# A change to a kernel

A Trainium2 kernel in raw Bass. Each change is traced through the code before it is run; then its result is given, and at the end why.

## The inputs

From the reference program:

~~~python
D_MODEL = 1024
BATCH = 1
SEQ = 256
DEPTH = 1
CHUNK = 64
SG_BLOCK = 128
A_WIDTH = 1024
A_GROUPS = 8
A_GROUP_DIM = A_WIDTH // A_GROUPS
B_WIDTH = 1024
B_GROUPS = 8
CONV_WIDTH = 3
D_FF = 4 * D_MODEL
N_BRANCHES = 2
EPS = 1e-6
IN_COLS = 2 * A_WIDTH + 3 * B_WIDTH + N_BRANCHES * D_MODEL
D_MIX = D_MODEL
D_MLSTM = D_MIX // 2
D_MOBA = D_MIX - D_MLSTM
MLSTM_HEADS = 4
MLSTM_HEAD_DIM = D_MLSTM // MLSTM_HEADS
MLSTM_CHUNK = 64
CONV_WIDTH_2 = 4
MOBA_HEADS = 8
MOBA_HEAD_DIM = D_MOBA // MOBA_HEADS
MOBA_BLOCK = 256
MOBA_TOPK = 3
MOBA_Q_CHUNK = 32
N_GROUPS = 4
EXPERTS_PER_GROUP = 8
N_EXPERTS = N_GROUPS * EXPERTS_PER_GROUP
EXPERT_TOPK = 2
D_EXPERT = 512
MOE_ROW_BLOCK = 256
IN_COLS_2 = 4 * D_MLSTM + 2 * MLSTM_HEADS + 3 * D_MOBA
_drawn_inputs = setup_inputs
def setup_inputs(seed=0):
    out = dict(first_inputs(seed))
    for name, value in second_inputs(seed + 1).items():
        if name != "x":
            out[name + "_2"] = value
    return out
def setup_inputs(seed=0):
    import zlib
    import numpy as np
    out = dict(_drawn_inputs(seed))
    spreads = {}
    factors = {'b_gate': 8.0,
     'b_ada_2': 2.906,
     'g_norm1_2': 8.0,
     'b_conv_2': 8.0,
     'g_mlstm_head_2': 8.0,
     'g_norm2_2': 5.031,
     'b_router_group_2': 8.0,
     'b_router_expert_2': 8.0,
     'g_final_2': 2.86}
    for name, (base, spread) in spreads.items():
        noise = np.random.default_rng([zlib.crc32(name.encode()), seed]).standard_normal(out[name].shape)
        drawn = base * np.exp(spread * noise) if base else spread * noise
        out[name] = __import__('jax').numpy.asarray(drawn.astype(out[name].dtype))
    for name, factor in factors.items():
        out[name] = (out[name] * factor).astype(out[name].dtype)
    return out
~~~

## The kernel

This version passes the check below. Parts that the changes do not touch are left out, as marked.

~~~python
import numpy as np
import concourse.bass as bass
from concourse import mybir
DT = mybir.dt
# ... lines 5 to 10 stand in the diff
EPS = 1e-6
D = 1024
BIG = 1.0e30
FAR = 4096.0
NE = 32
SLOTS = 64
NOV = 8
RAW = 6
RING = 3
# ... lines 20 to 41 left out
TURNED = {"x": 0, "a": 4, "z": 8, "b": 12, "m": 16, "f": 20, "x2": 24, "mix": 28, "x3": 30}
SPLIT = {"h": 0, "a": 8, "c": 12, "m": 16, "f": 20, "n": 28, "mx": 36}
X_AT = {"1": 0, "2": 4, "3": 8, "4": 12}
ST_AT = {"1": 0, "2": 2}
# ... lines 46 to 52 stand in the diff
OUT = {"ml0": 1, "av0": 2, "av1": 3, "ml1": 4}
ROWS = {4: 1, 5: 2}
class Half:
    def __init__(self, i, kind, src, chunks, info, nth, raw, before):
        self.i, self.kind, self.src, self.chunks, self.info = i, kind, src, chunks, info
        self.nth = nth
        self.raw, self.before = raw, before
# ... lines 60 to 66 left out
class Kit:
    def __init__(self, nc, A, out):
        self.A, self.out, self.nc = A, out, nc
        self.S = Sems(nc)
        self.bank = [nc.alloc_psum_tensor(f"bank{i}", [128, 512], F32) for i in range(8)]
# ... lines 72 to 74 left out
        def slot(name, k, shape, dt=F32, off=0):
            n = int(np.prod(shape[1:])) * 4
            assert off + n <= 8192, name
            return nc.alloc_sbuf_tensor_at(name, shape, dt, offset=slots + 8192 * k + off)
        def small(name, shape, dt=F32):
            n = (int(np.prod(shape[1:])) * 4 + 31) // 32 * 32
            t = nc.alloc_sbuf_tensor_at(name, shape, dt, offset=rest[0])
            rest[0] += n
            assert rest[0] <= 229360, name
            return t
        self.raw = [nc.alloc_sbuf_tensor_at(f"raw{i}", [128, 2048], F32, offset=base + 8192 * i) for i in range(RAW)]
        self.whi = [nc.alloc_sbuf_tensor_at(f"whi{i}", [128, 2048], F32R, offset=base + 8192 * (RAW + i))
                    for i in range(RING)]
        self.wlo = [nc.alloc_sbuf_tensor_at(f"wlo{i}", [128, 2048], F32R, offset=base + 8192 * (RAW + RING + i))
                    for i in range(RING)]
        self.cst = small("cst", [128, NCST])
        self.vec = small("vec", [128, NVEC])
        self.st = small("st", [128, 128])
        self.tab = small("tab", [128, 6, 2, 32])
        self.ovf = small("ovf", [128, 32], I32)
        self.sc = small("silu_c", [128, 8])
        self.ada_cols = small("ada_cols", [128, 32])
        self.a1 = small("a1", [128, 8])
        self.a2c = small("a2c", [128, 8])
        self.acol = small("acol", [128, 2, 4])
# ... lines 100 to 105 stand in the diff
        self.ow = small("ow", [128, 2, NOV])
        self.x = slot("x", 0, [128, 2, 1024])
        self.hh = slot("hh", 1, [128, 8, 256], F32R)
# ... lines 109 to 121 left out
        self.gate1b = slot("gate1b", 11, [128, 1024])
# ... lines 123 to 164 left out
        self.mix = slot("mix", 10, [128, 2, 1024])
        self.junk1 = slot("junk1", 1, [128, 128], F32, 4096)
        self.ghb = slot("ghb", 1, [128, 512], F32, 4608)
# ... lines 168 to 177 stand in the diff
        self.th = nc.alloc_sbuf_tensor_at("th", [128, 2, 1024], F32R, offset=base + 8192 * RAW)
        self.tl = nc.alloc_sbuf_tensor_at("tl", [128, 2, 1024], F32R, offset=base + 8192 * (RAW + RING))
        self.XT = nc.alloc_sbuf_tensor_at("XT", [128, 5, 8, SLOTS], F32, offset=slots)
# ... lines 181 to 195 left out
    def C(self, n, lo=0, hi=None, rows=slice(0, 128)):
        return self.cst[rows, CST[n] + lo:CST[n] + (CW[n] if hi is None else hi)]
    def V(self, n, k, rows=slice(0, 128)):
        return self.vec[rows, VEC[n] + k:VEC[n] + k + 1]
    def stat(self, k, n=1):
        return self.st[:, k:k + n]
    def order_weights(self):
        A, self.halves, self.of, n_ada = self.A, [], {"mm": [], "ada": []}, [0]
        self.piece_of, self.in_raw = {}, {}
        def add(kind, src, chunks, info=None):
# ... lines 206 to 253 left out
        part = {"gu": A["w_expert_gate_up_2"], "d": A["w_expert_down_2"]}
# ... lines 255 to 267 left out
    def expert_buffers(self, slot, base):
        S, n_mm = self.S, len(self.mm)
        self.ebuf = []
        def buffer(tensor, sem, before, *freed):
            self.ebuf.append((tensor, S[sem], before, freed))
# ... lines 273 to 278 stand in the diff
                    buffer(slot(f"es{k}", k, [128, 2048]), f"es{k}", 0, ("out_mm", OUT["ml1"]))
            else:
                h = self.in_raw[r]
                buffer(self.raw[r], f"raw{r}", h.loaded, ("lo", h.nth + 1))
        buffer(slot("es10", 10, [128, 2048]), "es10", 0, ("turned", TURNED["mix"] + 2))
        assert (n_mm - RING) % RING == 0
        for n in range(n_mm - RING + 1, n_mm):
            for k, side in enumerate(("whi", "wlo")):
                w = (n % RING) + RING * k
                t = self.nc.alloc_sbuf_tensor_at(f"e_{side}{n % RING}", [128, 2048], F32, offset=base + 8192 * (RAW + w))
# ... lines 289 to 295 stand in the diff
    def landed(self, h, c):
        return (self.S[f"first{c // 2}"], 16) if h.i == 0 else (self.S[f"raw{h.raw}"], h.loaded)
    def hidden(self, j):
# ... lines 299 to 305 left out
    def weights(self, i):
        return self.ebuf[i % len(self.ebuf)][0]
    def loaded(self, i):
        _, sem, before, _ = self.ebuf[i % len(self.ebuf)]
        return sem, before + 16 * (i // len(self.ebuf) + 1)
    def place_psum(self):
        S, self.at, self.before = self.S, {}, {}
        freed = [None] * 8
        def use(name, *places):
            self.at[name] = [self.bank[b] for b, _, _ in places]
            self.before[name] = [freed[b] for b, _, _ in places if freed[b] is not None]
            for b, sem, value in places:
                freed[b] = (S[sem], value)
# ... lines 319 to 401 left out
        use("av0", (2, "x_lo", SPLIT["mx"] + 1))
        use("av1", (3, "x_lo", SPLIT["mx"] + 2))
        use("ml1", (5, "mnum", 3), (4, "mnum", 4))
        use("shift", (0, "router", ROUTER["br"]))
# ... lines 406 to 418 stand in the diff
        def block_uses(base, n):
            p0 = base // 4
            for q in range(4):
                use(f"gat{p0}_{q}", ((2, 3, 1, 2)[q], f"xt{q % 2}", 4 * p0 + q // 2 * 2 + 2))
# ... lines 423 to 439 left out
def pe_program(e, K):
    S, raw, whi, wlo, bank, C = K.S, K.raw, K.whi, K.wlo, K.bank, K.C
    def free(use):
        for sem, value in K.before[use]:
            e.wait_ge(sem, value)
    def turn(use, src, k):
# ... lines 446 to 451 left out
        m.then_inc(S["turned"], 1)
# ... lines 453 to 464 left out
    def part(side, n, c):
        if n in PIECED and c < 3:
            e.wait_ge(S[f"{side}_p"], 3 * PIECED.index(n) + c + 1)
        elif n in PIECED or c == 0:
            e.wait_ge(S[side], n + 1)
    def dense_half(n, xh, xl, hf, banks, start, stop, ready=None, each=None):
        s = n % RING
        for c in range(4):
            k = 4 * hf + c
            part("hi", n, c)
            if ready:
                e.wait_ge(S["x_hi"], ready(k))
            for t in range(2):
                o = banks[t][:, :]
                a_h, a_l = xh[:, k, 128 * t:128 * t + 128], xl[:, k, 128 * t:128 * t + 128]
                r_h, r_l = whi[s][:, 512 * c:512 * c + 512], wlo[s][:, 512 * c:512 * c + 512]
                e.matmul(o, a_h, r_h, start=start and c == 0, stop=False)
                if t == 0:
                    part("lo", n, c)
                e.matmul(o, a_h, r_l, start=False, stop=False)
                if ready and t == 0:
                    e.wait_ge(S["x_lo"], ready(k))
                m = e.matmul(o, a_l, r_h, start=False, stop=stop and c == 3)
            if each and c < 2:
                each(c)
        m.then_inc(S["used"], 1)
    def dense(use, n, xh, xl, ready=None, mid=None):
# ... lines 492 to 496 left out
    def dense_turned(use, n, xh, xl, ready=None, mid=None, each=None):
# ... lines 498 to 523 left out
    for _ in range(4):
# ... lines 525 to 615 left out
    for g in range(1, 8):
# ... lines 617 to 620 left out
        ff2_half(g - 1, 0, 40 + 4 * g, (0, 1)).then_inc(S["used"], 1)
        ff2_half(g - 1, 1, 41 + 4 * g, (0, 1)).then_inc(S["used"], 1)
    e.wait_ge(S["zl"], 16)
    def turn_x2(t, ks):
        for k in ks:
# ... lines 626 to 628 left out
            if t:
                m.then_inc(S["turned"], 1)
    for t in range(2):
        for q in range(2):
            if t and q:
                for k in range(4):
                    free(f"x2T{k}")
                e.wait_ge(S["x"], X_AT["2"] + 2)
# ... lines 637 to 639 left out
            if t and q:
                m0.then_inc(S["used"], 1)
                m1.then_inc(S["used"], 1)
# ... lines 643 to 651 left out
    def last_rows():
        free("adar10")
        e.wait_ge(S["ada_st"], 8 * 11 + 8)
        for k in range(2):
# ... lines 656 to 665 stand in the diff
    e.wait_ge(S["x"], X_AT["2"] + 4)
    turn_x2(1, (2, 3))
    free("adac6")
    e.wait_ge(S["ada_st"], 8 * 9 + 8)
    last_cols((6, 7))
    free("Rb")
# ... lines 672 to 722 left out
    def att_turn(half):
        e.wait_ge(S["att"], 2 * half + 2)
        free(f"pt{half}")
        for i in range(12):
# ... lines 727 to 729 left out
            if i % 4 == 3:
                m.then_inc(S["pt_mm"], 1)
# ... lines 732 to 764 left out
    free("shift")
    e.wait_ge(S["router"], ROUTER["sum"])
    e.matmul(K.at["shift"][0][:, 0:36], C("ones"), K.wrq[:, :], start=True, stop=True).then_inc(S["shift_mm"], 1)
    def turn_h(t):
        free(f"mxT{t}")
        e.wait_ge(S["hm"], 4 * t + 4)
# ... lines 771 to 798 stand in the diff
    def route(t, g):
# ... lines 800 to 810 stand in the diff
            m.then_inc(S["route_mm"], 1)
    def keep_x(t, q):
        free(f"moe{2 * t + q}")
        return e.matmul(K.at[f"moe{2 * t + q}"][0][:, :], C("ident"), K.x[:, t, 512 * q:512 * q + 512], start=True,
                        stop=False, skip_group_check=True)
    last(0, 0)
    last(0, 1)
# ... lines 818 to 845 stand in the diff
            if p == 0 and q == 2:
                e.wait_ge(S["tl"], 3)
            b = K.at[f"gat{p}_{q}"][0]
            for c in range(2):
                o = 128 * (2 * q + c)
                for i, (src, t) in enumerate(((K.th, 0), (K.tl, 0), (K.th, 1), (K.tl, 1))):
# ... lines 852 to 856 left out
        def turn_p(p):
            free(f"turn{p}")
            e.wait_ge(S["PP"], 2 * (p // 2) + 2)
            if p == 0:
                e.wait_ge(S["rt"], RT["weights"])
# ... lines 862 to 893 left out
        def down(j, halves=(0, 1)):
# ... lines 895 to 970 left out
def act_program(e, K):
    S, raw, whi, bank, V, stat = K.S, K.raw, K.whi, K.bank, K.V, K.stat
# ... lines 973 to 987 left out
        e.activation(junk, src, ACT.Square, accum_out=stat(k)).then_inc(S["sq"], 1)
    def root(nth, k, w=2):
        e.wait_ge(S["ms"], nth)
        e.activation(stat(k, w), stat(k, w), ACT.Sqrt).then_inc(S["sd"], 1)
# ... lines 992 to 1007 left out
    for q in range(8):
# ... lines 1009 to 1011 left out
        e.activation(K.hh[:, q, :], K.at[f"xT{q % 4}"][0][:, 256 * (q // 4):256 * (q // 4) + 256], ACT.Copy,
                     scale=V("g_mix", q)).then_inc(S["x_hi"], 1)
# ... lines 1014 to 1023 left out
    def leave(use, p, dst, o, fn, done, scaled=True):
# ... lines 1025 to 1128 left out
    def f_hi(q):
        e.wait_ge(S["used"], 36)
        for k in (2 * q, 2 * q + 1):
            e.wait_ge(S["turned"], TURNED["f"] + k + 1)
            for c in range(2):
                e.activation(K.fh[:, 2 * k + c, :], K.at[f"fT{k}"][0][:, 256 * c:256 * c + 256], ACT.Copy,
                             scale=V("g_ff", 2 * k + c)).then_inc(S["x_hi"], 1)
# ... lines 1136 to 1207 left out
    def conv2(c0):
        e.wait_ge(S["gw_s"], 4)
        e.wait_ge(S["qT"], 2 if c0 == 0 else 4)
        for c in range(c0, c0 + 4):
            e.activation(K.qc[:, c, :], K.qT[:, c, :], ACT.Identity, scale=V("conv2", 24 + c),
                         bias=V("bconv2", c)).then_inc(S["conv0"], 1)
# ... lines 1214 to 1218 left out
    for s_ in range(2):
        e.wait_ge(S["pen"], 2)
        d = K.ET[:, :, s_, 128 * s_:256]
        e.activation(d, d, ACT.Exp, scale=-1.0).then_inc(S["et_e"], 1)
# ... lines 1223 to 1227 left out
    e.wait_ge(S["used"], 82)
# ... lines 1229 to 1235 left out
    for half in range(2):
        Sx = K.SX[half]
        e.wait_ge(S["mix_mm"], MIX["s"] + half + 1)
# ... lines 1239 to 1242 left out
    for half in range(2):
        Sx, k = K.SX[half], 72 + 28 * half
        e.wait_ge(S["mx"], 3 * half + 3)
        for hq in range(4):
            for t, o in ((0, slice(0, 128)), (1, slice(128, 384))):
                e.activation(Sx[:, hq, o], Sx[:, hq, o], ACT.Exp, bias=stat(k + 4 * t + hq), scale=ASC,
                             accum_out=stat(k + 8 + 4 * t + hq)).then_inc(S["exp"], 1)
    e.wait_ge(S["used"], 84)
    for t in range(2):
        e.activation(K.vmt[:, t, :, 0:128], K.at["VM"][t][:, :].rearrange("p (h d) -> p h d", h=4),
                     ACT.Copy).then_inc(S["vmt"], 1)
    hi(85)
# ... lines 1255 to 1261 stand in the diff
            i = 4 * t + h
            e.wait_ge(S["mnum"], 2 * t + h // 2 + 1)
            if i:
                e.wait_ge(S["sq"], 16 + i)
# ... lines 1266 to 1272 stand in the diff
    leave("OM", 42, K.omt, 0, ACT.Sigmoid, "omt", False)
    def mix_hi(k, n):
        e.wait_ge(S["out_mm"], OUT[f"av{k - 2}"])
        e.activation(K.mxh[:, 2 * k:2 * k + 2, :], two(K.at[f"av{k - 2}"][0]), ACT.Copy).then_inc(S["x_hi"], 1)
    def head_hi(t):
        e.wait_ge(S["turned"], TURNED["mix"] + 1 + t)
# ... lines 1279 to 1283 left out
    head_squares(1)
    root(6, 44, 4)
    root(7, 60, 4)
# ... lines 1287 to 1298 stand in the diff
                     K.at[f"x3T{t}{g}"][0][:, :].rearrange("p (c s) -> p c s", c=4), ACT.Copy).then_inc(S["h2T_a"], 1)
    def normed(t):
        e.wait_ge(S["rs"], 8 + t)
        e.wait_ge(S["used"], len(K.mm) - RING + 1)
        e.activation(K.th[:, t, :], K.x[:, t, :], ACT.Copy, scale=stat(4 * t)).then_inc(S["th"], 1)
    x3_squares(0, 0)
    x3_squares(0, 1)
    root(8, 0, 1)
    turned_x(0, 0)
    turned_x(0, 1)
# ... lines 1309 to 1322 stand in the diff
        e.wait_ge(S["rt"], RT["gap"])
        e.activation(rs[:, :, 8:9], rs[:, :, 8:9], ACT.Exp).then_inc(S["rx"], 1)
    def blocks(base, n):
# ... lines 1326 to 1353 left out
        def gathered(p, q):
# ... lines 1355 to 1357 left out
            for c in range(2):
                k = 2 * q + c
                for o, i, n in K.ring_of(p):
                    b = K.at[f"gat{p}_{q}"][0][:, 256 * c + SLOTS * i:256 * c + SLOTS * (i + n)]
                    m = e.activation(K.XT[:, o:o + n, k, :], b.rearrange("p (x s) -> p x s", x=n), ACT.Identity,
                                     scale=K.a2c[:, k:k + 1], bias=K.ada_cols[:, 16 + k:17 + k])
# ... lines 1364 to 1398 left out
    for t in range(2):
        e.wait_ge(S["comb" if t else "comb_t0"], NE)
        for n in range(2):
            if n:
                e.wait_ge(S["fin"], 2 * t + 1)
            e.activation(K.sqx[:, t, 512 * n:512 * n + 512], K.at[f"moe{2 * t + n}"][0][:, :], ACT.Square,
                         scale=1.0 / 32, accum_out=stat(8 * t + n)).then_inc(S["sq"], 1)
# ... lines 1406 to 1411 left out
def dve_program(e, K):
    S, raw, whi, wlo, bank, C, V, stat = K.S, K.raw, K.whi, K.wlo, K.bank, K.C, K.V, K.stat
# ... lines 1414 to 1448 left out
        e.tensor_scalar(stat(k, w), stat(k, w), 1.0 / n, EPS, ALU.mult, ALU.add).then_inc(S["ms"], 1)
# ... lines 1450 to 1541 left out
        e.tensor_tensor(K.cl[:, o, :], K.y[:, o, :], K.ch[:, o, :].bitcast(F32), ALU.subtract).then_inc(S["x_lo"], 1)
# ... lines 1543 to 1667 left out
    e.tensor_scalar(stat(28, 2), stat(28, 2), 1.0 / D, EPS * EPS, ALU.mult, ALU.add).then_inc(S["ms"], 1)
# ... lines 1669 to 1672 left out
        e.tensor_scalar(K.diag[:, t, :], C("ident"), stat(28 + t), None, ALU.mult).then_inc(S["diag"], 1)
    e.tensor_scalar(stat(24, 2), stat(24, 2), 1.0 / D, EPS, ALU.mult, ALU.add).then_inc(S["ms"], 1)
# ... lines 1675 to 1749 left out
    for s_ in range(2):
        d = K.ET[:, :, s_, 128 * s_:128 * s_ + 128]
        e.tensor_tensor(d, d, C("pen_st").unsqueeze(1).broadcast_to([128, 4, 128]), ALU.add).then_inc(S["pen"], 1)
# ... lines 1753 to 1759 left out
    for half in range(2):
        Sx, k = K.SX[half], 72 + 28 * half
        b = K.at[f"att{half}"]
        e.wait_ge(S["mix_mm"], MIX["s"] + half + 1)
        e.tensor_tensor(Sx[:, :, 0:128], b[0][:, :].rearrange("p (h s) -> p h s", h=4),
                        pen.broadcast_to([128, 4, 128]), ALU.add).then_inc(S["S_d"], 1)
        for q in range(2):
            e.wait_ge(S["S_a"], 2 * half + q + 1)
            e.tensor_tensor(Sx[:, 2 * q:2 * q + 2, 256:384],
                            b[1 + q][:, :].rearrange("p (h s) -> p h s", h=2)[:, :, 128:256],
                            pen.broadcast_to([128, 2, 128]), ALU.add).then_inc(S["S_d"], 1)
        e.wait_ge(S["S_d"], 3 * half + 3)
        e.tensor_reduce(stat(k, 4), Sx[:, :, 0:128], AX, ALU.max, negate=False).then_inc(S["mx"], 1)
        e.tensor_reduce(stat(k + 4, 4), Sx[:, :, 128:384], AX, ALU.max, negate=False).then_inc(S["mx"], 1)
        e.wait_ge(S["mx"], 3 * half + 2)
        e.tensor_scalar(stat(k, 8), stat(k, 8), -ASC, None, ALU.mult).then_inc(S["mx"], 1)
    e.wait_ge(S["et_e"], 2)
    for h in range(4):
        e.wait_ge(S["mix_mm"], MIX["m"] + h + 1)
# ... lines 1779 to 1782 left out
    for half in range(2):
# ... lines 1784 to 1787 left out
        for t, o in ((0, slice(0, 128)), (1, slice(128, 384))):
            e.tensor_tensor(Sx[:, :, o], Sx[:, :, o],
                            stat(k + 16 + 4 * t, 4).unsqueeze(2).broadcast_to([128, 4, o.stop - o.start]),
                            ALU.mult).then_inc(S["att"], 1)
# ... lines 1792 to 1801 stand in the diff
        e.wait_ge(S["out_mm"], OUT[f"ml{t}"])
        for n in range(2):
            if n:
                e.wait_ge(S["mden"], 4 * t + 2)
            for i in range(2):
                d, s_ = b[i][:, 0:258].rearrange("p (h d) -> p h d", h=2)[:, :, 128], stat(k + 2 * i, 2)
                if n:
                    ins = e.scalar_tensor_tensor(out=s_, in0=d, scalar=-1.0, in1=s_, op0=ALU.mult, op1=ALU.max)
                else:
                    ins = e.tensor_tensor(s_, d, K.ecol[:, t, 2 * i:2 * i + 2], ALU.max)
                ins.then_inc(S["mden"], 1)
# ... lines 1813 to 1815 left out
        for i in range(2):
            e.tensor_tensor(K.mix[:, t, 256 * i:256 * i + 256].rearrange("p (h d) -> p h d", h=2),
                            b[i][:, 0:258].rearrange("p (h d) -> p h d", h=2)[:, :, 0:128],
                            stat(k + 2 * i, 2).unsqueeze(2).broadcast_to([128, 2, 128]), ALU.mult).then_inc(S["mnum"], 1)
# ... lines 1820 to 1825 left out
    e.tensor_tensor(K.wrp[:, :, :], K.wr[:, :, :], K.ada_cols[:, 16:24].unsqueeze(2).broadcast_to([128, 8, 36]),
                    ALU.mult).then_inc(S["router"], 1)
    e.wait_ge(S["router"], ROUTER["sum"] - 1)
    e.tensor_reduce(K.wrq[:, :], K.wrp[:, :, :].rearrange("p c n -> p n c"), AX, ALU.add).then_inc(S["router"], 1)
    lo(87)
    e.scalar_tensor_tensor(out=K.a2c[:, :], in0=K.ada_cols[:, 24:32], scalar=1.0, in1=K.vec[:, VEC["g2"]:VEC["g2"] + 8],
                           op0=ALU.add, op1=ALU.mult).then_inc(S["router"], 1)
    e.wait_ge(S["router"], ROUTER["a2c"])
    def mix_lo(k, n):
        e.wait_ge(S["x_hi"], SPLIT["mx"] + n)
        e.tensor_tensor(K.mxl[:, 2 * k:2 * k + 2, :], two(K.at[f"av{k - 2}"][0]),
                        K.mxh[:, 2 * k:2 * k + 2, :].bitcast(F32), ALU.subtract).then_inc(S["x_lo"], 1)
# ... lines 1838 to 1841 left out
    for t in range(2):
        e.tensor_tensor(K.omt[:, t, :], K.omt[:, t, :], K.ghb[:, :], ALU.mult).then_inc(S["og"], 1)
        k = 44 + 16 * t
        e.wait_ge(S["sq"], 20 + 4 * t)
        e.tensor_scalar(stat(k, 4), stat(k, 4), 1.0 / 128, EPS, ALU.mult, ALU.add).then_inc(S["ms"], 1)
    e.tensor_tensor(K.wrs[:, :, :], K.wr[:, :, :], K.a2c[:, :].unsqueeze(2).broadcast_to([128, 8, 36]),
                    ALU.mult).then_inc(S["router"], 1)
    e.wait_ge(S["shift_mm"], 1)
    e.tensor_tensor(K.brb[:, :], K.brb[:, :], K.at["shift"][0][:, 0:36], ALU.add).then_inc(S["router"], 1)
    for t in range(2):
        k = 44 + 16 * t
        e.wait_ge(S["sd"], 6 + t)
        e.reciprocal(stat(k, 4), stat(k, 4)).then_inc(S["rs"], 1)
        e.wait_ge(S["rs"], 6 + t)
# ... lines 1856 to 1860 left out
    def head_lo(t):
        e.wait_ge(S["x_hi"], SPLIT["mx"] + 3 + t)
        e.tensor_tensor(K.mxl[:, 0:4, 128 * t:128 * t + 128],
                        K.at[f"mxT{t}"][0][:, :].rearrange("p (c s) -> p c s", c=4),
                        K.mxh[:, 0:4, 128 * t:128 * t + 128].bitcast(F32), ALU.subtract).then_inc(S["x_lo"], 1)
    lo(88)
# ... lines 1867 to 1887 stand in the diff
        e.wait_ge(S["rs"], 8 + t)
# ... lines 1889 to 1904 stand in the diff
    e.wait_ge(S["router"], ROUTER["br"])
    e.wait_ge(S["rs"], 9)
    for t in range(2):
        e.scalar_tensor_tensor(out=lg[:, t, :], in0=K.at["route"][0][:, 36 * t:36 * t + 36], scalar=stat(4 * t),
                               in1=K.brb[:, :], op0=ALU.mult, op1=ALU.add).then_inc(S["lg"], 1)
    e.wait_ge(S["lg"], 2)
    n_rt = [0]
    def step(ins):
        n_rt[0] += 1
        ins.then_inc(S["rt"], 1)
# ... lines 1915 to 1939 stand in the diff
    e.wait_ge(S["route_mm"], ROUTE["rank"] + 1)
    ranked = K.at["rank"][0][:, 0:64].rearrange("p (t n) -> p t n", t=2)
    def weigh(part):
        if part == 0:
# ... lines 1944 to 1950 stand in the diff
            step(e.reciprocal(rs[:, :, 9:10], rs[:, :, 9:10]))
            step(e.tensor_tensor(rs[:, :, 9:10], rs[:, :, 9:10], rs[:, :, 1:2], ALU.mult))
            step(e.tensor_tensor(rs[:, :, 8:9], rs[:, :, 8:9], rs[:, :, 9:10], ALU.mult))
            step(e.tensor_tensor(WT, WT, wide(rs[:, :, 9:10], 32), ALU.mult))
            step(e.tensor_tensor(T2, T2, wide(rs[:, :, 8:9], 32), ALU.mult))
            step(e.tensor_tensor(WT, WT, T2, ALU.add))
    e.memset(stat(32, 2), 1.0).then_inc(S["warm"], 1)
# ... lines 1958 to 1960 left out
    def counted(ins):
        n_cn[0] += 1
        ins.then_inc(S["cn"], 1)
# ... lines 1964 to 1988 left out
    def blocks(base, n, rank):
        def one_hots(p, rank=rank):
            if p > 0:
                e.wait_ge(S["turnP"], 2 * p)
            for t in range(2):
                src = rank[:, t, 4 * p - base:4 * p - base + 4].unsqueeze(2).broadcast_to([128, 4, SLOTS])
# ... lines 1995 to 2006 left out
        def middle(j):
            e.wait_ge(S["silu"], j + 1)
            last = K.hidden(j) is not K.HT
# ... lines 2010 to 2057 left out
    with e.If(count > 0):
# ... lines 2059 to 2061 left out
        hot = cnt[:, 5, :].unsqueeze(1).broadcast_to([128, 2, 32])
        counted(e.scalar_tensor_tensor(out=T0, in0=kb, scalar=float(SLOTS), in1=RK, op0=ALU.mult, op1=ALU.add))
        for j in range(NOV):
# ... lines 2065 to 2073 left out
            counted(e.tensor_tensor(T1, WT, hot, ALU.mult))
            counted(e.tensor_reduce(ow[:, :, j:j + 1], T1, AX, ALU.add))
        blocks(NE, NOV, ok)
        e.wait_ge(S["comb"], NE + NOV)
    e.wait_ge(S["comb_t0"], NE)
    e.wait_ge(S["l_gfb"], 16)
    def gained(t, n):
        if n == 0:
            e.wait_ge(S["sq"], 29 + 2 * t)
        e.tensor_tensor(K.fin[:, t, 512 * n:512 * n + 512], K.at[f"moe{2 * t + n}"][0][:, :],
                        K.gfb[:, 512 * n:512 * n + 512], ALU.mult).then_inc(S["fin"], 1)
    def mean(t):
        k = 8 * t
        e.wait_ge(S["sq"], 30 + 2 * t)
        e.scalar_tensor_tensor(out=stat(k), in0=stat(k), scalar=EPS, in1=stat(k + 1), op0=ALU.add,
                               op1=ALU.add).then_inc(S["ms"], 1)
    def scaled(t):
        k = 8 * t
        e.wait_ge(S["sd"], 10 + t)
        e.reciprocal(stat(k), stat(k)).then_inc(S["rs"], 1)
        e.wait_ge(S["rs"], 10 + t)
# ... lines 2095 to 2105 left out
def pool_program(e, K):
    S, A = K.S, K.A
# ... lines 2108 to 2111 left out
        elif g in (8, 9):
            e.wait_ge(S["m"], 4)
        elif g in (6, 7):
# ... lines 2115 to 2126 left out
    e.dma_start(K.gvb[:, :], A["norm_v_g"].broadcast_to([128, 1024])).then_inc(S["l_ws"], 16)
    e.wait_ge(S["raw4"], 16)
    e.dma_start(K.bgb[:, :], A["b_gate"].broadcast_to([128, 2048])).then_inc(S["l_ws"], 16)
    e.wait_ge(S["raw5"], 16)
    e.dma_start(K.nfb[:, :], A["norm_final_g"].broadcast_to([128, 1024])).then_inc(S["l_ws"], 16)
# ... lines 2132 to 2140 left out
    e.wait_ge(S["used"], 72)
    e.memset(K.vmt[:, :, :, 128:129], 1.0).then_inc(S["gw_z"], 1)
    e.dma_start(K.ghb[:, :], A["g_mlstm_head_2"].broadcast_to([128, 512])).then_inc(S["l_late"], 16)
    e.dma_start(K.wr[:, :, 0:4], A["w_router_group_2"][0].rearrange("(c p) n -> p c n", p=128)).then_inc(S["l_late"], 16)
    e.dma_start(K.wr[:, :, 4:36], A["w_router_expert_2"][0].rearrange("(c p) n -> p c n", p=128)).then_inc(S["l_late"], 16)
    e.dma_start(K.brb[:, 0:4], A["b_router_group_2"].broadcast_to([128, 4])).then_inc(S["l_late"], 16)
    e.dma_start(K.brb[:, 4:36], A["b_router_expert_2"].broadcast_to([128, 32])).then_inc(S["l_late"], 16)
# ... lines 2148 to 2150 left out
    e.dma_start(K.Mb[:, :, :].rearrange("p h n -> p (h n)"),
                K.m_row.rearrange("h n -> (h n)").unsqueeze(0).broadcast_to([128, 1024])).then_inc(S["l_M"], 16)
def sp_program(e, K):
    S, A = K.S, K.A
    def load(h):
        o = h.before
        if h.i == 0:
            for c in range(2):
                e.dma_start(K.raw[0][:, 1024 * c:1024 * c + 1024].rearrange("p (c n) -> p c n", c=2),
                            h.src[:, 2 * c:2 * c + 2, :]).then_inc(S[f"first{c}"], 16)
            e.dma_start(K.cst[:, CW["ident"]:NCST], A["cst"][:, CW["ident"]:NCST]).then_inc(S["l_cst"], 16)
# ... lines 2162 to 2167 left out
        e.dma_start(K.raw[h.raw][:, :].rearrange("p (c n) -> p c n", c=h.chunks), h.src).then_inc(S[f"raw{h.raw}"], 16)
    def load_expert(i, src):
# ... lines 2170 to 2175 left out
        sem, _ = K.loaded(i)
        if i == K.n_static - 1:
            e.dma_start(K.weights(i)[:, 0:1024], src[:, 0:1024]).then_inc(S["first0"], 16)
            e.dma_start(K.weights(i)[:, 1024:2048], src[:, 1024:2048]).then_inc(sem, 16)
            return
        e.dma_start(K.weights(i)[:, :], src).then_inc(sem, 16)
    e.dma_start(K.cst[:, 0:CW["ident"]], A["cst"][:, 0:CW["ident"]]).then_inc(S["l_x0"], 16)
    e.dma_start(K.x[:, 0, :], A["x"][0, 0:128, :]).then_inc(S["l_x0"], 16)
# ... lines 2184 to 2190 stand in the diff
            load_expert(early[h.i], K.experts[early[h.i]][0])
    for i in range(len(early), K.n_static):
        load_expert(i, K.experts[i][0])
# ... lines 2194 to 2202 left out
    e.dma_start(K.gfb[:, :], A["g_final_2"].broadcast_to([128, 1024])).then_inc(S["l_gfb"], 16)
# ... lines 2204 to 2208 left out
    K = Kit(nc, A, out)
# ... lines 2210 to 2253 left out
def make(nc, arrays):
    A = {k: nc.dram_tensor(f"in_{k}", a.shape, F32, kind="ExternalInput").ap() for k, a in arrays.items()}
# ... lines 2256 to 2266 left out
~~~

## The check

Each version is built for the chip and then run in the instruction-level simulator with its race detector on. The run must end, and the outputs must be finite and agree with the reference within bounds. A version can fail by a data race, a semaphore race, a deadlock, NaN or inf, wrong values, a read of memory that it has not written, or a refusal by the build. The simulator fills memory that was never written with NaN and refuses most reads of bytes that still belong to an earlier tile.

## Change 1, to the kernel above

~~~diff
--- before.py
+++ after.py
@@ -5,6 +5,7 @@
 F32 = DT.float32
 F32R = DT.float32r
 I32 = DT.int32
+U32 = DT.uint32
 ACT = mybir.ActivationFunctionType
 ALU = mybir.AluOpType
 AX = mybir.AxisListType.X
@@ -46,7 +47,7 @@
 COUNTED = 25
 ROUTER = {"sum": 2, "a2c": 3, "wrs": 4, "br": 5}
 ROUTE = {"rank": 1, "over": 2}
-RT = {"max": 1, "tops": 5, "mask": 19, "rank": 20, "gap": 23, "weights": 30}
+RT = {"max": 1, "mask": 15, "rank": 16, "gap": 19, "weights": 26}
 CONV0 = {"1": 0, "2": 8}
 CONV = {"1": 0, "2": 16}
 MIX = {"s": 0, "m": 2}
@@ -100,6 +101,8 @@
         self.ecol = small("ecol", [128, 2, 4])
         self.lg = small("lg", [128, 2, 36])
         self.rs = small("rs", [128, 2, 16])
+        self.top = small("top", [128, 2, 8])
+        self.top_at = small("top_at", [128, 2, 8], U32)
         self.cnt = small("cnt", [128, 8, 32])
         self.wsl = small("wsl", [128, 4])
         self.ok = small("ok", [128, 2, NOV])
@@ -168,10 +171,10 @@
         self.wr = slot("wr", 1, [128, 8, 36], F32, 6656)
         self.brb = slot("brb", 1, [128, 36], F32, 7808)
         self.SX = [slot("S0", 4, [128, 4, 384]), slot("S1", 8, [128, 4, 384])]
-        self.PTt = [slot("PTt0", 3, [128, 4, 384]), slot("PTt1", 4, [128, 4, 384])]
+        self.PTt = [slot("PTt0", 4, [128, 4, 384]), slot("PTt1", 8, [128, 4, 384])]
         self.mxh = slot("mxh", 5, [128, 8, 256], F32R)
         self.mxl = slot("mxl", 6, [128, 8, 256], F32R)
-        self.gx = slot("gx", 3, [128, 2, 1024])
+        self.gx = slot("gx", 1, [128, 512], F32, 4608)
         self.junk4 = slot("junk4", 1, [128, 2, 512])
         self.wrs = slot("wrs", 11, [128, 8, 36], F32, 6144)
         self.h2T = slot("h2T", 8, [128, 8, 256])
@@ -273,6 +276,7 @@
         buffer(slot("es12", 12, [128, 2048]), "es12", 0)
         for r in (*range(RAW // 2, RAW), None, *range(RAW // 2)):
             if r is None:
+                buffer(slot("es3", 3, [128, 2048]), "es3", 0, ("mix_mm", MIX["s"] + 2))
                 buffer(slot("es7", 7, [128, 2048]), "es7", 0, ("mix_mm", MIX["m"] + 4))
                 buffer(slot("es4", 4, [128, 2048]), "es4", 0, ("out_mm", OUT["av1"]))
                 for k in (9, 2):
@@ -289,7 +293,6 @@
                 buffer(t, f"e_{side}{n % RING}", 0, ("used", n + 1))
         for k in (5, 6):
             buffer(slot(f"es{k}", k, [128, 2048]), f"es{k}", 0, ("used", n_mm))
-        buffer(slot("es3", 3, [128, 2048]), "es3", 0, ("x", X_AT["3"] + 4))
         buffer(slot("es8", 8, [128, 2048]), "es8", 0, ("route_mm", 1))
     def acc(self, g):
         return self.ada_acc[g - 4 if 6 <= g < 10 else g % 2]
@@ -406,13 +409,12 @@
         use("wo2_0", (6, "gx", 1), (7, "gx", 3))
         use("mxT0", (1, "x_lo", SPLIT["mx"] + 3))
         use("mxT1", (0, "x_lo", SPLIT["mx"] + 4))
-        use("wo2_1", (4, "gx", 2), (5, "gx", 4))
+        use("wo2_1", (4, "gx", 2), (5, "gx", 4), (3, "gx", 5))
         use("route", (2, "lg", 2))
-        use("x3T00", (3, "h2T_a", 1))
+        use("x3T00", (6, "h2T_a", 1))
         use("x3T01", (1, "h2T_a", 2))
         use("x3T10", (0, "h2T_a", 3))
-        use("x3T11", (6, "h2T_d", 1))
-        use("warm", (3, "h2T_a", 1))
+        use("x3T11", (4, "h2T_d", 2))
         use("rank", (1, "rt", RT["rank"]))
         for k in range(4):
             use(f"moe{k}", (4 + k, "fin", k + 1))
@@ -656,10 +658,6 @@
             m = e.matmul(K.at["adar10"][0][64 * k:64 * k + 64, :], C("ones", 0, 64), K.acc(10 + k)[:, :], start=True,
                          stop=True)
         m.then_inc(S["ada_r"], 1)
-    def stay_busy(n, use, w=512):
-        free(use)
-        for _ in range(n):
-            e.matmul(K.at[use][0][:, 0:w], C("ident"), K.cst[:, 0:w], start=True, stop=True)
     e.wait_ge(S["x"], X_AT["2"] + 3)
     turn_x2(1, (0, 1))
     last_rows()
@@ -771,28 +769,46 @@
         for c in range(4):
             m = e.transpose(K.at[f"mxT{t}"][0][:, 128 * c:128 * c + 128], K.mix[:, t, 128 * c:128 * c + 128], C("ident"))
         m.then_inc(S["turned"], 1)
-    for g in range(2):
-        free(f"wo2_{g}")
-        dense_half(86 + g, K.mxh, K.mxl, 1, K.at[f"wo2_{g}"], True, False, (lambda k: SPLIT["mx"] + k // 2 - 1),
-                   turn_h if g else None)
-    def last(t, g, chunks=range(4)):
+    free("wo2_0")
+    dense_half(86, K.mxh, K.mxl, 1, K.at["wo2_0"], True, False, (lambda k: SPLIT["mx"] + k // 2 - 1))
+    quarters = [(0, K.at["wo2_1"][0], slice(0, 512)), (1, K.at["wo2_1"][1], slice(0, 256)),
+                (1, K.at["wo2_1"][2], slice(256, 512))]
+    free("wo2_1")
+    s = 87 % RING
+    for c in range(4):
+        part("hi", 87, c)
+        part("lo", 87, c)
+        e.wait_ge(S["x_lo"], SPLIT["mx"] + 2)
+        for t, b, w in quarters:
+            a_h, a_l = K.mxh[:, 4 + c, 128 * t:128 * t + 128], K.mxl[:, 4 + c, 128 * t:128 * t + 128]
+            r = slice(512 * c + w.start, 512 * c + w.stop)
+            e.matmul(b[:, w], a_h, whi[s][:, r], start=c == 0, stop=False)
+            e.matmul(b[:, w], a_h, wlo[s][:, r], start=False, stop=False)
+            m = e.matmul(b[:, w], a_l, whi[s][:, r], start=False, stop=False)
+        if c < 2:
+            turn_h(c)
+    m.then_inc(S["used"], 1)
+    def last(t, g, chunks=range(4), h=None):
         n = 88 + g
-        s, o = n % RING, K.at[f"wo2_{g}"][t][:, :]
+        w = slice(0, 512) if h is None else slice(256 * h, 256 * h + 256)
+        s, o = n % RING, K.at[f"wo2_{g}"][t + (h or 0)][:, w]
         e.wait_ge(S["hi"], n + 1)
         for c in chunks:
             e.wait_ge(S["x_lo"], SPLIT["mx"] + t + 3)
             a_h, a_l = K.mxh[:, c, 128 * t:128 * t + 128], K.mxl[:, c, 128 * t:128 * t + 128]
-            r_h, r_l = whi[s][:, 512 * c:512 * c + 512], wlo[s][:, 512 * c:512 * c + 512]
+            r = slice(512 * c + w.start, 512 * c + w.stop)
+            r_h, r_l = whi[s][:, r], wlo[s][:, r]
             e.matmul(o, a_h, r_h, start=False, stop=False)
             e.wait_ge(S["lo"], n + 1)
             e.matmul(o, a_h, r_l, start=False, stop=False)
             m = e.matmul(o, a_l, r_h, start=False, stop=c == 3)
         if chunks[-1] == 3:
-            m.then_inc(S["used" if t else "wo2"], 1)
-    def turn_x(t, g):
-        free(f"x3T{t}{g}")
-        e.wait_ge(S["x"], X_AT["3"] + 2 * t + g + 1)
-        for c in range(4):
+            m.then_inc(S["used" if t and h != 0 else "wo2"], 1)
+    def turn_x(t, g, h=None):
+        if not h:
+            free(f"x3T{t}{g}")
+        e.wait_ge(S["x"], X_AT["3"] + 2 * t + g + (h or 0) + 1)
+        for c in range(4) if h is None else (2 * h, 2 * h + 1):
             m = e.transpose(K.at[f"x3T{t}{g}"][0][:, 128 * c:128 * c + 128],
                             K.x[:, t, 512 * g + 128 * c:512 * g + 128 * c + 128], C("ident"))
         m.then_inc(S["turned"], 1)
@@ -800,11 +816,11 @@
         if t == 0 and g == 0:
             free("route")
             e.wait_ge(S["router"], ROUTER["wrs"])
-        if t and g:
-            e.wait_ge(S["h2T_d"], 1)
-        else:
+        if not (t and g):
             e.wait_ge(S["h2T_a"], 2 * t + g + 1)
         for c in range(4 * g, 4 * g + 4):
+            if t and g and c % 2 == 0:
+                e.wait_ge(S["h2T_d"], c // 2 - 1)
             m = e.matmul(K.at["route"][0][:, 36 * t:36 * t + 36], K.h2T[:, c, 128 * t:128 * t + 128], K.wrs[:, c, :],
                          start=c == 0 and t == 0, stop=c == 7 and t == 1, skip_group_check=True)
         if t and g:
@@ -818,28 +834,27 @@
     last(1, 0)
     turn_x(0, 0)
     turn_x(0, 1)
-    last(1, 1, (0, 1))
+    last(1, 1, (0, 1), 0)
+    last(1, 1, (0, 1), 1)
     route(0, 0)
     turn_x(1, 0)
     route(0, 1)
-    last(1, 1, (2, 3))
+    last(1, 1, (2, 3), 0)
+    last(1, 1, (2, 3), 1)
     route(1, 0)
-    stay_busy(1, "warm")
-    turn_x(1, 1)
-    stay_busy(1, "warm", 256)
+    turn_x(1, 1, 0)
+    turn_x(1, 1, 1)
     route(1, 1)
     keep_x(0, 0)
     keep_x(0, 1)
     keep_x(1, 0)
     keep_x(1, 1)
-    stay_busy(2, "warm")
     MK = K.tab[:, 1, :, :]
     free("rank")
     e.wait_ge(S["rt"], RT["mask"])
     b = K.at["rank"][0]
     e.matmul(b[:, 0:64], C("lt"), MK.rearrange("p t n -> p (t n)"), start=True, stop=False, skip_group_check=True)
     e.matmul(b[:, 32:64], C("ones"), MK[:, 0, :], start=False, stop=True, skip_group_check=True).then_inc(S["route_mm"], 1)
-    stay_busy(1, "warm")
     def blocks(base, n, weight):
         def gather(p, q):
             free(f"gat{p}_{q}")
@@ -1255,7 +1270,7 @@
     def flat(half):
         return K.PTt[half][:, :, :].rearrange("p h s -> p (h s)")
     def probs_turned(half):
-        e.wait_ge(S["pt_mm"], 3 * half + 2)
+        e.wait_ge(S["pt_mm"], 3 * half + 3)
         e.activation(flat(half)[:, 512:1024], K.at[f"pt{half}"][1][:, :], ACT.Copy).then_inc(S["pt_a"], 1)
     def head_squares(t):
         for h in range(4):
@@ -1266,7 +1281,6 @@
             squares(K.mix[:, t, 128 * h:128 * h + 128], 44 + 16 * t + h, K.junk1[:, :])
     probs_turned(0)
     hi(86)
-    e.wait_ge(S["pt_mm"], 3)
     probs_turned(1)
     hi(87)
     head_squares(0)
@@ -1287,12 +1301,13 @@
     hi(89)
     head_hi(0)
     head_hi(1)
-    def x3_squares(t, g):
-        e.wait_ge(S["x"], X_AT["3"] + 2 * t + g + 1)
+    def x3_squares(t, g, h=None):
+        e.wait_ge(S["x"], X_AT["3"] + 2 * t + g + (h or 0) + 1)
         if t:
             e.wait_ge(S["sq"], 25 + g)
-        e.activation(K.junk4[:, g, :], K.x[:, t, 512 * g:512 * g + 512], ACT.Square, scale=1.0 / 32,
-                     accum_out=stat(4 * t + g)).then_inc(S["sq"], 1)
+        o, w = (0, 512) if h is None else (256 * h, 256)
+        e.activation(K.junk4[:, g, o:o + w], K.x[:, t, 512 * g + o:512 * g + o + w], ACT.Square, scale=1.0 / 32,
+                     accum_out=stat(4 * t + g + (h or 0))).then_inc(S["sq"], 1)
     def turned_x(t, g):
         e.wait_ge(S["turned"], TURNED["x3"] + 2 * t + g + 1)
         e.activation(K.h2T[:, 4 * g:4 * g + 4, 128 * t:128 * t + 128],
@@ -1309,14 +1324,16 @@
     x3_squares(1, 0)
     normed(0)
     turned_x(1, 0)
-    x3_squares(1, 1)
-    root(9, 4, 1)
+    x3_squares(1, 1, 0)
+    x3_squares(1, 1, 1)
+    e.wait_ge(S["ms"], 9)
+    e.wait_ge(S["sq"], 29)
+    e.activation(stat(4), stat(6), ACT.Sqrt, bias=stat(4)).then_inc(S["sd"], 1)
     normed(1)
     rs = K.rs
     e.wait_ge(S["rt"], RT["max"])
     e.activation(rs[:, :, 14:15], rs[:, :, 0:1], ACT.Copy, scale=-1.0).then_inc(S["rx"], 1)
     e.wait_ge(S["rx"], 1)
-    e.wait_ge(S["rt"], RT["tops"])
     for t in range(2):
         e.activation(rs[:, t, 8:12], K.lg[:, t, 0:4], ACT.Exp, bias=rs[:, t, 14:15]).then_inc(S["rx"], 1)
     def exp_gap():
@@ -1792,10 +1809,8 @@
     lo(85)
     def probs_turned(half):
         d = K.PTt[half][:, :, :].rearrange("p h s -> p (h s)")
+        e.wait_ge(S["pt_mm"], 3 * half + 3)
         for i in (0, 2):
-            e.wait_ge(S["pt_mm"], 3 * half + i + 1)
-            if half == 1:
-                e.wait_ge(S["pt_mm"], 3)
             e.tensor_copy(d[:, 512 * i:512 * i + 512], K.at[f"pt{half}"][i][:, :]).then_inc(S["pt_d"], 1)
     def heads(t):
         k, b = 40 + 16 * t, K.at[f"ml{t}"]
@@ -1867,21 +1882,25 @@
     head_lo(0)
     head_lo(1)
     lo(89)
-    def x3_out(t, g):
-        if t:
+    def x3_out(t, g, h=None):
+        if t and h != 0:
             e.wait_ge(S["used"], 89 + g)
         else:
-            e.wait_ge(S["wo2"], g + 1)
+            e.wait_ge(S["wo2"], 3 if t else g + 1)
         e.wait_ge(S["xn"], 2)
         e.wait_ge(S["ada_rows"], 2)
-        o, i = slice(512 * g, 512 * g + 512), 2 * t + g + 1
-        e.tensor_tensor(K.gx[:, t, o], K.at[f"wo2_{g}"][t][:, :], K.gate1b[:, o], ALU.mult).then_inc(S["gx"], 1)
+        p = slice(0, 512) if h is None else slice(256 * h, 256 * h + 256)
+        o, i = slice(512 * g + p.start, 512 * g + p.stop), 2 * t + g + (h or 0) + 1
+        if i > 1 and not h:
+            e.wait_ge(S["x"], X_AT["3"] + i - 1)
+        e.tensor_tensor(K.gx[:, p], K.at[f"wo2_{g}"][t + (h or 0)][:, p], K.gate1b[:, o], ALU.mult).then_inc(S["gx"], 1)
         e.wait_ge(S["gx"], i)
-        e.tensor_tensor(K.x[:, t, o], K.x[:, t, o], K.gx[:, t, o], ALU.add).then_inc(S["x"], 1)
+        e.tensor_tensor(K.x[:, t, o], K.x[:, t, o], K.gx[:, p], ALU.add).then_inc(S["x"], 1)
     def x3_rms(t):
         e.wait_ge(S["sq"], 26 + 2 * t)
         e.scalar_tensor_tensor(out=stat(4 * t), in0=stat(4 * t), scalar=EPS, in1=stat(4 * t + 1), op0=ALU.add,
                                op1=ALU.add).then_inc(S["ms"], 1)
+    def x3_root(t):
         e.wait_ge(S["sd"], 8 + t)
         e.reciprocal(stat(4 * t), stat(4 * t)).then_inc(S["rs"], 1)
     def normed_lo(t, o=slice(0, 1024)):
@@ -1889,16 +1908,22 @@
         e.wait_ge(S["th"], t + 1)
         e.scalar_tensor_tensor(out=K.tl[:, t, o], in0=K.x[:, t, o], scalar=stat(4 * t), in1=K.th[:, t, o].bitcast(F32),
                                op0=ALU.mult, op1=ALU.subtract).then_inc(S["tl"], 1)
+    e.memset(K.tab[:, 3, :, 0:1], -3.0e38).then_inc(S["router"], 1)
     x3_out(0, 0)
     x3_out(0, 1)
     x3_rms(0)
+    x3_root(0)
     x3_out(1, 0)
     normed_lo(0)
-    x3_out(1, 1)
-    e.wait_ge(S["turned"], TURNED["x3"] + 4)
-    e.tensor_copy(K.h2T[:, 4:8, 128:256],
-                  K.at["x3T11"][0][:, :].rearrange("p (c s) -> p c s", c=4)).then_inc(S["h2T_d"], 1)
+    x3_out(1, 1, 0)
+    x3_out(1, 1, 1)
     x3_rms(1)
+    for h in range(2):
+        e.wait_ge(S["turned"], TURNED["x3"] + 4 + h)
+        e.tensor_copy(K.h2T[:, 4 + 2 * h:6 + 2 * h, 128:256],
+                      K.at["x3T11"][0][:, 256 * h:256 * h + 256].rearrange("p (c s) -> p c s",
+                                                                           c=2)).then_inc(S["h2T_d"], 1)
+    x3_root(1)
     lg, rs = K.lg, K.rs
     WT, MK, RK, T0, T1, T2 = (K.tab[:, k, :, :] for k in range(6))
     e.wait_ge(S["route_mm"], 1)
@@ -1915,25 +1940,34 @@
         e.wait_ge(S["rt"], n_rt[0])
     def wide(ap, n):
         return ap.broadcast_to([128, 2, n])
-    def first_max(src, n, top, hot, tmp, op=ALU.is_equal):
-        io = C("iota32", 0, n).unsqueeze(1).broadcast_to([128, 2, n])
-        step(e.tensor_reduce(top, src, AX, ALU.max))
-        step(e.tensor_tensor(tmp, src, wide(top, n), ALU.is_lt))
-        step(e.scalar_tensor_tensor(out=tmp, in0=tmp, scalar=FAR, in1=io, op0=ALU.mult, op1=ALU.add))
-        step(e.tensor_reduce(rs[:, :, 15:16], tmp, AX, ALU.min))
-        step(e.tensor_tensor(hot, io, wide(rs[:, :, 15:16], n), op))
-    G, E_ = lg[:, :, 0:4], lg[:, :, 4:36]
-    first_max(G, 4, rs[:, :, 0:1], rs[:, :, 4:8], rs[:, :, 8:12], ALU.not_equal)
+    def issue(ins):
+        n_rt[0] += 1
+        ins.then_inc(S["rt"], 1)
+        return n_rt[0]
+    G, E_, top, at = lg[:, :, 0:4], lg[:, :, 4:36], K.top, K.top_at
+    io = C("iota32").unsqueeze(1).broadcast_to([128, 2, 32])
+    below, behind = T2[:, :, 0:4], T2[:, :, 8:12]
+    issue(e.tensor_reduce(rs[:, :, 0:1], G, AX, ALU.max))
     for t in range(2):
-        e.scalar_tensor_tensor(out=T1[:, t, :].rearrange("p (g n) -> p g n", g=4),
-                               in0=rs[:, t, 4:8].unsqueeze(2).broadcast_to([128, 4, 8]), scalar=-BIG,
-                               in1=E_[:, t, :].rearrange("p (g n) -> p g n", g=4), op0=ALU.mult,
-                               op1=ALU.add).then_inc(S["rt"], 1)
-    n_rt[0] += 2
-    e.wait_ge(S["rt"], n_rt[0])
-    first_max(T1, 32, rs[:, :, 2:3], WT, T0)
-    step(e.scalar_tensor_tensor(out=T1, in0=WT, scalar=-2 * BIG, in1=T1, op0=ALU.mult, op1=ALU.add))
-    first_max(T1, 32, rs[:, :, 3:4], T2, T0)
+        issue(e.tensor_tensor_scan(T0[:, t, 1:5], lg[:, t, 0:4], lg[:, t, 0:4], -3.0e38, ALU.max, ALU.max))
+    e.wait_ge(S["rt"], 1)
+    issue(e.tensor_tensor(below, G, wide(rs[:, :, 0:1], 4), ALU.is_lt))
+    e.wait_ge(S["rt"], 3)
+    step(e.tensor_tensor(behind, T0[:, :, 0:4], wide(rs[:, :, 0:1], 4), ALU.is_ge))
+    step(e.tensor_tensor(rs[:, :, 4:8], below, behind, ALU.max))
+    for t in range(2):
+        issue(e.scalar_tensor_tensor(out=T1[:, t, :].rearrange("p (g n) -> p g n", g=4),
+                                     in0=rs[:, t, 4:8].unsqueeze(2).broadcast_to([128, 4, 8]), scalar=-BIG,
+                                     in1=E_[:, t, :].rearrange("p (g n) -> p g n", g=4), op0=ALU.mult, op1=ALU.add))
+    for t in range(2):
+        e.wait_ge(S["rt"], 7 + t)
+        issue(e.max(top[:, t, :], T1[:, t, :]))
+    for t in range(2):
+        e.wait_ge(S["rt"], 9 + t)
+        issue(e.max_index(at[:, t, :], top[:, t, :], T1[:, t, :]))
+    e.wait_ge(S["rt"], 12)
+    issue(e.tensor_tensor(WT, io, wide(at[:, :, 0:1], 32), ALU.is_equal))
+    step(e.tensor_tensor(T2, io, wide(at[:, :, 1:2], 32), ALU.is_equal))
     step(e.tensor_tensor(MK, WT, T2, ALU.add))
     assert n_rt[0] == RT["mask"]
     normed_lo(1, slice(0, 512))
@@ -1944,7 +1978,7 @@
             e.wait_ge(S["rx"], 3)
             step(e.tensor_reduce(rs[:, :, 1:2], rs[:, :, 8:12], AX, ALU.add))
             step(e.reciprocal(rs[:, :, 1:2], rs[:, :, 1:2]))
-            step(e.tensor_tensor(rs[:, :, 8:9], rs[:, :, 3:4], rs[:, :, 2:3], ALU.subtract))
+            step(e.tensor_tensor(rs[:, :, 8:9], top[:, :, 1:2], top[:, :, 0:1], ALU.subtract))
         else:
             e.wait_ge(S["rx"], 4)
             step(e.tensor_scalar(rs[:, :, 9:10], rs[:, :, 8:9], 1.0, None, ALU.add))
@@ -2184,7 +2218,8 @@
     e.dma_start(K.x[:, 1, :], A["x"][0, 128:256, :]).then_inc(S["l_x1"], 16)
     e.dma_start(K.vec[:, :], A["vecs"]).then_inc(S["l_vec"], 16)
     early = {LATE + 2 + k: k for k in range(4)}
-    early[len(K.halves) - 2] = 4
+    early[len(K.halves) - 4] = 4
+    early[len(K.halves) - 2] = 5
     for h in K.halves:
         load(h)
         if h.i in early:
~~~

### Trace

1. Hunks in order.
- `U32` alias added.
- `RT` renumbered: mask 15, rank 16, gap 19, weights 26; "tops" dropped.
- New small tiles `top` and `top_at`.
- `PTt` moves to slots 4 and 8. `gx` shrinks to [128, 512] at slot 1 + 4608.
- `es3` moves earlier in the expert ring, freed by `mix_mm` 2.
- PSUM: `wo2_1` gets a third bank (3), `x3T00` goes to bank 6, `x3T11` to bank 4, "warm" is removed.
- PE: `stay_busy` removed, half 87 split into three quarters, `last` and `turn_x` take `h`, `route` waits per pair.
- ACT: `probs_turned` waits for all three; `x3_squares(1, 1)` becomes two calls; the second root is fused by a bias.
- DVE: `probs_turned`, `x3_out`, `x3_rms`/`x3_root`, a memset of `tab`, two `h2T_d` copies, top-k by scan/max/max_index.
- SP: `early` gains an entry.

2. Count of `rt`. The reduce is 1, the scans 2 and 3, `below` 4, `behind` 5, their max 6, the masks 7 and 8, `max` 9 and 10, `max_index` 11 and 12, `WT` 13, `T2` 14, `MK` 15. That equals `RT["mask"]`. Rank is 16, the three steps of `weigh(0)` reach 19, and the seven steps of part 1 reach 26. All constants agree.

3. Is the top-k logic right? `T0[:, t, 1:5]` holds the running max and column 0 holds -3e38, so `T0[:, :, 0:4]` is the max before each group. `behind` is 1 where an earlier group already reached the max, so the max of the two flags is 0 only at the first maximum. T1 leaves eight live experts, and `max` returns eight values, so the -1e30 entries stay out. `at` is U32 beside an fp32 iota; the Vector engine converts integers on load, exact for small indices. Scratch now lies in T2, so ACT's `rs[:, t, 8:12]` write no longer needs "tops".

4. Does the memset of column 0 precede `behind`? It raises `router` to 6, and DVE later waits only for 5. It is issued on the same queue before `x3_out(0, 0)`, and many later DVE instructions are waited on in between (`gx` 1 to 5, then `rt` 3). The Trainium skill gives VectorE a strict FIFO queue and says one intervening DVE op removed the measured stale read. This is covered by the waits on those later DVE instructions rather than directly waited, and not a fault.

5. Does PTt overwrite a live S? `PTt[0]` shares slot 4 with S0 and `PTt[1]` shares slot 8 with S1. Both writers wait for `pt_mm` 3*half+3, that is 3 and 6, after all twelve transposes of that half. Slot 4 is reused after `out_mm` av1, which is 3. In slot 8, `h2T` comes after the x3 transposes, behind the attention products on PE. What else may occupy slots 3 and 8 is in left-out lines.

6. `gx` at slot 1 spans 4608 to 6656, the bytes of `ghb`, whose last printed reader is the `og` product earlier on DVE. `wr` starts at 6656 and `junk4` ends at 4096. Reuse: i = 2, 3, 4 wait for `x` 8+i-1; i = 5 skips that wait but writes columns 256 to 511, whose last reader was i = 3, covered by the wait at i = 4. This closes.

7. Banks. The `gx` order is (0,0)=1, (0,1)=2, (1,0)=3, (1,1,0)=4, (1,1,1)=5, matching bank 6 at 1, bank 7 at 3, bank 4 at 2, bank 5 at 4, bank 3 at 5. `last(1, 1, .., h)` indexes `wo2_1[1 + h]`, which is bank 5 columns 0 to 255 and bank 3 columns 256 to 511, as `quarters` opened them with start. moe0 waits for `h2T_d` 2 and moe2 for `h2T_a` 1.

8. Counts around them. `wo2`: 1, 2, then 3 from h = 0; `x3_out(1,1,0)` waits for 3. `used` reaches 88 after half 87, 89 after `last(1,0)`, 90 after h = 1; `x3_out` waits for 89 and 90. `x` reaches 12 and 13, as `turn_x` waits. `turned` reaches 34 and 35, as the copies wait. `h2T_d` 1 and 2 match `c // 2 - 1` at c = 4 and 6.

9. SP: does the early wait for `mix_mm` 2 block weights that the scores need? Only halves len-3 onward lie behind it, loaded for the last products. No cycle shows in the printed lines.

10. ACT statistics. `x3_squares(1, 1)` is now two calls, so `sq` gains one increment. From `e.wait_ge(S["sq"], 25 + g)`, (0,0) is 25 and (0,1) is 26; (1,0) is 27, (1,1,0) is 28, (1,1,1) is 29. `x3_rms(1)` waits for 28, covering stats 4 and 5. ACT waits for `sq` 29 and `ms` 9, then computes sqrt(stat 6 + stat 4). Locally right.

11. Who waits on `sq` later? The final squares were 29, 30 for t = 0 and 31, 32 for t = 1. They are now 30, 31 and 32, 33. Were the waits moved? `gained` still has `e.wait_ge(S["sq"], 29 + 2 * t)` and `mean` still has `e.wait_ge(S["sq"], 30 + 2 * t)`; no hunk touches them. No hunk removes another square: `head_squares` keeps its four per tile, and `sq` 20 + 4t is unchanged.

12. Run the tail. For t = 0, n = 0 ACT waits for `comb_t0` = 32 and reads bank moe0 (bank 4) for the square that gives 30. DVE waits for `comb_t0` 32 and `l_gfb`, then `sq` 29, already met long before by `x3_squares(1, 1, 1)`. So `gained(0, 0)` reads bank 4 with nothing ordering it against ACT's read. The Trainium skill says ScalarE and VectorE on one bank and quadrant at once collide, reads included.

13. `mean(0)` waits for 30, which is now only the first square. It reads `stat(k + 1)`, stat 1, which the second square writes at `sq` 31 after `fin` 1. ACT's write and DVE's read of stat 1 are unordered. For t = 1, `mean(1)` waits for 32, the first square, while stat 9 comes at 33. Lines 2095 to 2105 are left out, but the order of the DVE calls cannot give these reads the missing increment, unless a hidden line waits for a higher `sq`.

14. Weighing. The routing, bank and slot changes close on printed lines; the memset of `T0` column 0 is covered by the waits on later DVE instructions. The stale `sq` thresholds are certain by count: the added square shifts every final value by one. The expected first report is a race in the final norm: the ACT/DVE access to bank 4, or stat 1. Stale values could also give wrong numbers, but the race detector should stop the run first.

Verdict before the run: it fails with a data race (chance of passing: 4 in 100).

### Result

The version failed with a data race.

~~~text
PsumBankConflict: PSUM bank conflict (core 0): PE WRITE(bank4) and the earlier DVE READ(bank4) both use PSUM bank 4, partitions 0-31, and nothing orders them: the earlier instruction is DVE instruction #501 and engine PE is only synchronized with DVE instructions through #499.
Prior Instruction I-4114 : DVE TensorCopy wait:S[turned]>=34 out=[dt.float32@h2T_161_set+1152:[[2048, 128], [256, 2], [1, 128]]] in=[dt.float32@bank4_set:[[512, 128], [1, 256]]]  update:S[h2T_d]++1
Current Instruction I-8586 :  PE Matmult wait:S[x]>=13 out=[dt.float32@bank4_set+256:[[512, 128], [1, 128]]] in=[dt.float32@cst_61_set:[[800, 128], [1, 128]], dt.float32@x_80_set+1792:[[2048, 128], [1, 128]]] start_tensor_calc=True stop_tensor_calc=True is_transpose=True tile_size=(128, 128) tile_position=(0, 0) 
~~~

## Trying a fix

The message is about bank 4. DVE instruction #501 waits for `turned` 34, raised by `turn_x(1, 1, 0)`, and copies columns 0 to 255 out of `x3T11`. The PE Matmult is `turn_x(1, 1, 1)`: it waits only for `x` 13 and writes columns 256 to 383 of the same bank. DVE raises `x` 13 before the copy, so nothing orders the two; PE knows DVE only through #499. The change set this off by splitting the turn and the copy while keeping one bank in `use("x3T11", (4, "h2T_d", 2))`. Disjoint columns do not help, because a collision goes by bank and quadrant. A repair must separate the halves. Bank 5, free from `gx` 4 until `moe1`, does so and keeps them overlapping. The `sq` thresholds of steps 11 to 13 are a second slip: `gained` and `mean` each need one more.

~~~diff
--- before.py
+++ after.py
@@ -415,5 +415,5 @@
         use("x3T01", (1, "h2T_a", 2))
         use("x3T10", (0, "h2T_a", 3))
-        use("x3T11", (4, "h2T_d", 2))
+        use("x3T11", (4, "h2T_d", 1), (5, "h2T_d", 2))
         use("rank", (1, "rt", RT["rank"]))
         for k in range(4):
@@ -810,5 +810,5 @@
         e.wait_ge(S["x"], X_AT["3"] + 2 * t + g + (h or 0) + 1)
         for c in range(4) if h is None else (2 * h, 2 * h + 1):
-            m = e.transpose(K.at[f"x3T{t}{g}"][0][:, 128 * c:128 * c + 128],
+            m = e.transpose(K.at[f"x3T{t}{g}"][h or 0][:, 128 * c:128 * c + 128],
                             K.x[:, t, 512 * g + 128 * c:512 * g + 128 * c + 128], C("ident"))
         m.then_inc(S["turned"], 1)
@@ -1922,5 +1922,5 @@
         e.wait_ge(S["turned"], TURNED["x3"] + 4 + h)
         e.tensor_copy(K.h2T[:, 4 + 2 * h:6 + 2 * h, 128:256],
-                      K.at["x3T11"][0][:, 256 * h:256 * h + 256].rearrange("p (c s) -> p c s",
+                      K.at["x3T11"][h][:, 256 * h:256 * h + 256].rearrange("p (c s) -> p c s",
                                                                            c=2)).then_inc(S["h2T_d"], 1)
     x3_root(1)
@@ -2114,10 +2114,10 @@
     def gained(t, n):
         if n == 0:
-            e.wait_ge(S["sq"], 29 + 2 * t)
+            e.wait_ge(S["sq"], 30 + 2 * t)
         e.tensor_tensor(K.fin[:, t, 512 * n:512 * n + 512], K.at[f"moe{2 * t + n}"][0][:, :],
                         K.gfb[:, 512 * n:512 * n + 512], ALU.mult).then_inc(S["fin"], 1)
     def mean(t):
         k = 8 * t
-        e.wait_ge(S["sq"], 30 + 2 * t)
+        e.wait_ge(S["sq"], 31 + 2 * t)
         e.scalar_tensor_tensor(out=stat(k), in0=stat(k), scalar=EPS, in1=stat(k + 1), op0=ALU.add,
                                op1=ALU.add).then_inc(S["ms"], 1)
~~~

The first copy reads bank 4 while PE fills bank 5, whose old contents were read at `gx` 4. `moe0` and `moe1` then wait for `h2T_d` 1 and 2. The final norm waits for `sq` 30 and 31, then 32 and 33, which are the squares it needs, and ACT's second square still needs only `fin`. No new wait closes a cycle. The risk lies in left-out lines that count `sq` or `turned`, and in the new top-k, which has not run to its end. Chance of passing: 77 in 100.

The patched version passed the check.

The pass confirms that a bank per half keeps the two engines off one bank without ordering them, and that the rest of the change holds under the check; the patched version was not run on a chip. The patch cures the fault and gives up nothing: the first copy may still overlap the second turn. Separate banks were not the only repair, as the try's "must" has it: a PE wait for `h2T_d` 1 before the second half would also order the write after the read, but would end that overlap. The added `free` of bank 5 holds nothing back, since `x` 12 already follows `gx` 4. The raised `sq` waits went in together with it, so no run tested either hunk alone. No other printed place needs mending.

## Why change 1 failed

The rule counts banks and quadrants, and disjoint columns do not help: the Trainium skill's PSUM page says a TensorE write and a VectorE read on one bank and quadrant collide at different addresses too, raise `PSUM_COLLISION` and can return wrong data. A run on the chip would be at risk whenever the two overlap in time.

Before the change the block was turned whole: `turned` rose once, after all four transposes, and one copy followed it.

The trace in hindsight. The outcome was foretold, but from another cause. Steps 10 to 13 found stale `sq` waits in the final norm; the run stopped earlier, at the turned block's bank 4. The `sq` fault is sound by count on the printed lines, and the patched version raises those waits, but no run reached or isolated it.

Step 7 listed bank 4's uses and never set the second `turn_x` half against the first copy. Step 8 checked only counts.

False: step 14, "The routing, bank and slot changes close on printed lines", as to the banks: bank 4 stays open between `turned` 34 and the second half's write. False also: step 14's expected first report, "a race in the final norm".

Steps 5, 6 and 13 leaned partly on left-out lines. The pass shows no checker complaint about the `T0` memset of step 4.

To carry over. When a producer and its PSUM evacuation are split into halves, check whether the second half's PE write shares a bank and quadrant with the read of the first half, since disjoint columns still collide there unless something orders the two; and when an increment is added, recount the waits on that semaphore and raise those that must cover increments coming after the added one.
